# Two-layer transformer trunk: sequence mixers, residual layer norms, gated feed-forward blocks

A Trainium2 kernel in Tile, and a series of changes to it. Each change is traced through the code, then its result is given.

The kernel runs two layers over 256 tokens of width 2048, each a mixer, an output projection `out_proj` with a residual norm, and a gated feed-forward `ffn` whose chunks after the first two use a seven-product scheme. `load_half` brings weights in by DMA as `raw`, and ScalarE and VectorE split them into `whi` and `wlo`; `mm3` then sums three TensorE matmuls per 128-row slice into one PSUM bank. The split weights rotate over the pools listed in `rings`, and PSUM banks come from the tags `acc`, `tr`, `mx` and `un`. `mm_chunk` streams half by half, or with `tok_major` loads all halves first and finishes one token block before the next, so that the previous norm's `flip` can be stepped in between. Semaphores and slot releases are derived from the tile accesses; `high_priority`, `issue_after` and `keep_in_program_order` only steer the order.

## The inputs

The reference program's inputs, by name, type and shape:

~~~text
x: float32 [1, 256, 2048]
ab_w_in: float32 [1, 2048, 8192]
ab_w_out: float32 [1, 2048, 2048]
na_rpb: float32 [1, 8, 15, 31]
hg_lb_logits: float32 [1, 1024]
hg_norm_w: float32 [1, 1024]
cd_w_in: float32 [1, 2048, 2560]
cd_w_out: float32 [1, 2048, 2048]
pool_w: float32 [1, 4, 256, 256]
pool_scale: float32 [1, 1024]
d_q_norm: float32 [1, 128]
d_k_norm: float32 [1, 128]
ln_mix_g: float32 [2, 2048]
ln_mix_b: float32 [2, 2048]
ffn_w_gate: float32 [2, 2048, 5632]
ffn_w_up: float32 [2, 2048, 5632]
ffn_w_down: float32 [2, 5632, 2048]
ln_ffn_g: float32 [2, 2048]
ln_ffn_b: float32 [2, 2048]
~~~

## The kernel

This version passes the check below. Parts that the changes do not touch are left out, as marked.

~~~python
import math
from contextlib import ExitStack
import numpy as np
import concourse.bass as bass
import concourse.tile as tile
from concourse import mybir
from concourse._compat import with_exitstack
from concourse.masks import make_identity
F32 = mybir.dt.float32
F32R = mybir.dt.float32r
I32 = mybir.dt.int32
AF = mybir.ActivationFunctionType
ALU = mybir.AluOpType
PSUM = bass.MemoryType.PSUM
P = 128
T = 256
NT = T // P
D = 2048
KT = D // P
NCH = 512
HEADS = 8
HID = 5632
NHC = HID // NCH
GRID_W = 64
NA_COLS = 16
POOL_WINDOWS = (2, 4, 8, 16)
EDGE = max(POOL_WINDOWS) // 2
LEVELS = (1, 2, 4, 8, 16, 32, 64)
ALPHA = 4.0 ** 0.25
LN_EPS = 1e-5
RMS_EPS = 1e-6
QSCALE = 128 ** -0.5
FILL = -3.0e38
A_Q, A_K, A_V, H_Q, H_FF, H_FB, H_I, H_G = (8 * i for i in range(8))
def ab_plan():
    def chunk(kind, i):
        if kind in ("g", "v"):
            return [(H_G if kind == "g" else A_V) + 4 * i + a for a in range(4)]
        first, second = {"hgz": (H_FF, H_FB), "hgq": (H_Q, H_I), "qk": (A_Q, A_K)}[kind]
        return [first + 2 * i, first + 2 * i + 1, second + 2 * i, second + 2 * i + 1]
    return [((kind, i), chunk(kind, i)) for kind, i in AB_ORDER]
def cd_plan():
    return [
        ("kv", list(range(16, 20))),
        (("q", 0), list(range(8, 12))),
        (("q", 1), list(range(12, 16))),
        (("c", 0), list(range(0, 4))),
        (("c", 1), list(range(4, 8))),
    ]
AB_ORDER = (('hgz', 0), ('hgq', 0), ('hgz', 1), ('hgq', 1), ('g', 0), ('v', 0), ('qk', 0), ('qk', 1), ('hgz', 2), ('hgq', 2), ('hgz', 3), ('hgq', 3), ('v', 1), ('qk', 2), ('qk', 3), ('g', 1))
AB_OUT_GROUPS = (2, 0, 1, 3)
CD_OUT_GROUPS = (2, 0, 3, 1)
FIRST_STEP = 5
HELD = 6
FREE = 7
ROUNDS = (((2, 3), (0, 1)), ((4, 5), (2, 3)), ((6, 7), (4, 5)), ((8, 9), (6, 7)), ((10,), (8,)))
LAST = (9, 10)
SEVEN = (4, 5, 6, 7)
PLAIN = (0, 1, 2, 3)
GAPS = (2, 1, 1, 2)
@with_exitstack
def trunk(ctx: ExitStack, tc: tile.TileContext, a, out):
    nc = tc.nc
    mult, add, sub = ALU.mult, ALU.add, ALU.subtract
    cp = ctx.enter_context(tc.tile_pool(name="cp", bufs=1))
    wp = ctx.enter_context(tc.tile_pool(name="wp", bufs=1))
    ap_ = ctx.enter_context(tc.tile_pool(name="acts", bufs=1))
    sm = ctx.enter_context(tc.tile_pool(name="sm", bufs=4))
    banks = {}
    def open_banks(kind):
        if banks:
            banks["stack"].close()
        stack = ctx.enter_context(ExitStack())
        pool = stack.enter_context(tc.tile_pool(name="ps", bufs=1, space=PSUM, reuse_waits="tile"))
        banks.update(stack=stack, pool=pool, kind=kind)
    def bank(tag, bufs):
        return banks["pool"].tile([P, NCH], F32, tag=tag, name=tag, bufs=bufs)
    open_banks("uses")
    mhalf = cp.tile([P, 32], F32, name="mhalf")[:, :8]
    nc.gpsimd.memset(mhalf, -0.5)
    ident = cp.tile([P, P], F32, name="ident")
    make_identity(nc, ident)
    def acc():
        return bank("acc", 3 if banks["kind"] == "uses" else 4)
    def trp():
        return bank("tr", 2) if banks["kind"] == "uses" else bank("un", 4)
    def mxp():
        return bank("mx", 3)
    def transpose(o, src, eye):
        return nc.tensor.transpose(o, src, eye)
    def split(hi, lo, src):
        nc.scalar.copy(hi, src)
        return nc.vector.tensor_tensor(lo, src, hi.bitcast(F32), op=sub).ins
    pending = []
    rings = [(wp, 4)]
    turn = [0]
    def open_ring(pool, bufs):
        rings.append((pool, bufs))
        turn[0] = -12
    ahead = []
    held = [0]
    last_load = [None]
    low = []
    first = [True]
    idle_work = []
    def load_half(src, between=()):
        behind = ahead if held[0] > 0 else ()
        held[0] -= 1
        slots = [r for r in rings for _ in range(r[1])]
        pool, bufs = rings[0] if turn[0] < 0 else slots[turn[0] * 3 % len(slots) if len(slots) % 3 else turn[0] % len(slots)]
        turn[0] += 1
        with tc.high_priority(offset=400):
            raw = wp.tile([P, 2, NCH], F32, tag="raw", name="raw", bufs=4)
            hi = pool.tile([P, 2, NCH], F32R, tag="whi", name="whi", bufs=bufs)
            lo = pool.tile([P, 2, NCH], F32R, tag="wlo", name="wlo", bufs=bufs)
            parts = 1 + len(between)
            n = 2 // parts
            for i in range(parts):
# ... lines 119 to 125 left out
                with ExitStack() as order:
                    for ins in behind:
                        order.enter_context(tc.issue_after(ins))
                    low.append(split(hi[:, s, :], lo[:, s, :], raw[:, s, :]))
        return hi, lo
    def two(k):
        return k, k + 1
    later = []
    def half_done(n=1):
        for entry in list(later):
            entry[0] -= n
            if entry[0] <= 0:
                later.remove(entry)
                entry[1]()
    def mm_chunk(halves, lhs, outs, tok_major=False, after=None, before=None, seeded=False):
        n = len(halves)
        loaded = []
        def step():
            if next(pending[0], None) is None:
                pending.pop()
        def mms(i, tok, pin=False, kks=(0, 1)):
            hi, lo = loaded[i]
            for kk in kks:
                xh, xl = lhs(tok, halves[i][1][kk])
                to = halves[i][2] if len(halves[i]) > 2 else 0
                same = [j for j in range(n) if len(halves[j]) < 3 or halves[j][2] == to]
                first = i == same[0] and kk == 0
                last = i == same[-1] and kk == 1
                o = outs[tok][to] if len(halves[i]) > 2 else outs[tok]
                mm3(o, (xh, xl), (hi[:, kk, :], lo[:, kk, :]), first and not seeded, last, pin, skip_group_check=seeded)
        if tok_major:
            for i, half in enumerate(halves):
                src = half[0]
                if pending and i >= FREE:
                    held[0] = 1
                loaded.append(load_half(src))
            for tok in range(NT):
                for i in range(n):
                    if pending and i >= FIRST_STEP:
                        step()
                    mms(i, tok, True)
                    if pending and tok == 0:
                        held[0] = HELD
                while pending:
                    step()
                if after:
                    after(tok)
        else:
            for i, half in enumerate(halves):
                src = half[0]
                loaded.append(load_half(src, before(i) if before else ()))
                if i >= n // 2:
                    with tc.issue_after(low[-1]):
                        for work in idle_work[:2]:
                            work()
                    del idle_work[:2]
                for kks in ((0,), (1,)) if before and i == 0 else ((0, 1),):
                    for tok in range(NT):
                        mms(i, tok, kks=kks)
                half_done()
            if after:
                for tok in range(NT):
                    after(tok)
    def rstd_of(var, n, scale=None, eps=LN_EPS):
        r = sm.tile([P, 8], F32, tag="rstd", name="rstd", bufs=6)
        if scale is None:
            nc.vector.tensor_scalar(r[:, :n], var, eps, None, op0=add)
        else:
            nc.vector.tensor_scalar(r[:, :n], var, scale, eps, op0=mult, op1=add)
        nc.gpsimd.tensor_tensor(r[:, :n], r[:, :n], mhalf[:, :n], op=ALU.pow)
        return r
    def new_xT():
        xh = [ap_.tile([P, KT, P], F32R, tag=f"xTh{t}", name=f"xTh{t}") for t in range(NT)]
        xl = [ap_.tile([P, KT, P], F32R, tag=f"xTl{t}", name=f"xTl{t}") for t in range(NT)]
        return xh, xl
    def new_yT():
        yh = ap_.tile([P, 4, T], F32R, tag="yTh", name="yTh", bufs=4)
        yl = ap_.tile([P, 4, T], F32R, tag="yTl", name="yTl", bufs=4)
        return yh, yl
    def x_lhs(xT):
        return lambda tok, k: (xT[0][tok][:, k, :], xT[1][tok][:, k, :])
    def y_lhs(groups):
        def f(tok, k):
            g = groups[k // 4]
            s = slice(tok * P, (tok + 1) * P)
            return g[0][:, k % 4, s], g[1][:, k % 4, s]
        return f
    def transpose4(src, hi, lo, ahead_by=0):
        t = trp()
        for k in range(4):
            transpose(t[:, k * P : (k + 1) * P], src[:, k * P : (k + 1) * P], ident)
        v = t.rearrange("p (k t) -> p k t", k=4)
        with tc.high_priority(offset=ahead_by):
            return split(hi, lo, v)
    def split_tile(pool, shape, src, tag, bufs=1):
        hi = pool.tile(shape, F32R, tag=tag + "h", name=tag + "h", bufs=bufs)
        lo = pool.tile(shape, F32R, tag=tag + "l", name=tag + "l", bufs=bufs)
        if src is not None:
            split(hi, lo, src)
        return hi, lo
    def mm3(o, lhs, rhs, start, stop, pin=False, **more):
        for n, (a, b) in enumerate(((1, 0), (0, 0), (0, 1))):
            ins = nc.tensor.matmul(o, lhs[a], rhs[b], start=start and n == 0, stop=stop and n == 2, **more)
            if pin:
                tc.keep_in_program_order(ins)
    def at(pair, *ix):
        return pair[0][ix], pair[1][ix]
    def new_stats():
        return [sm.tile([P, 4, 6], F32, tag=f"st{t}", name=f"st{t}", bufs=1) for t in range(NT)]
    def residual_tools(res, gam, bet, betT, stats, defer=False):
        def seed(tok, n, psum, scale):
            with tc.high_priority(offset=400):
                nc.scalar.activation(psum, res[tok][:, n * NCH : (n + 1) * NCH], AF.Copy, scale=scale)
        def evac(tok, n, psum, keep=False):
            nc.vector.bn_stats(stats[tok][:, n, :], psum)
            if not keep:
                nc.scalar.copy(res[tok][:, n * NCH : (n + 1) * NCH], psum)
        def norm(tok, xT=None, out_rows=None, late={}):
            mv = sm.tile([P, 2], F32, tag="mv", name="mv", bufs=2)
            nc.vector.bn_aggr(mv, stats[tok])
            rstd = rstd_of(mv[:, 1:2], 1)
            def cols(j):
                s = slice(j * NCH, (j + 1) * NCH)
                return res[tok][:, s], gam[:, s], bet[:, s]
            def centre(j):
                r, g, _ = cols(j)
                return nc.vector.scalar_tensor_tensor(r, late.get(j, r), mv[:, 0:1], g, op0=sub, op1=mult)
            def scale(j):
                r, _, b = cols(j)
                return nc.vector.scalar_tensor_tensor(r, r, rstd[:, 0:1], b, op0=mult, op1=add)
            def store(j):
                nc.sync.dma_start(out_rows[tok * P : (tok + 1) * P, j * NCH : (j + 1) * NCH], cols(j)[0])
            if out_rows is None:
                for j in range(4):
                    dve = centre(j)
                for j in range(4):
                    r = cols(j)[0]
                    act = nc.scalar.activation(r, r, AF.Copy, scale=rstd[:, 0:1])
                ahead[:] = [dve.ins, act.ins]
                pending.append(flip(tok, xT))
            else:
                for j in (3, 0, 1):
                    tc.keep_in_program_order(centre(j))
                r, _, b = cols(3)
                nc.scalar.activation(r, r, AF.Copy, scale=rstd[:, 0:1])
                nc.gpsimd.tensor_tensor(r, r, b, op=add)
                for j in (0, 1, 2):
                    if j == 2:
                        tc.keep_in_program_order(centre(j))
                    tc.keep_in_program_order(scale(j))
                    store(j)
                store(3)
        def flip(tok, xT):
            for j in range(4):
                s = slice(j * NCH, (j + 1) * NCH)
                r = res[tok][:, s]
                with tc.high_priority(offset=1000):
                    t = mxp() if j % 2 else trp()
                    for k in range(4):
                        tc.keep_in_program_order(transpose(t[:, k * P : (k + 1) * P], r[:, k * P : (k + 1) * P], ident))
                    for part in range(2):
                        for k in range(4):
                            hi, lo = xT[0][tok][:, 4 * j + k, :], xT[1][tok][:, 4 * j + k, :]
                            tk, bk = t[:, k * P : (k + 1) * P], betT[:, 4 * j + k : 4 * j + k + 1]
                            if part == 0:
                                act = nc.scalar.activation(hi, tk, AF.Identity, bias=bk)
                            else:
                                dve = nc.vector.scalar_tensor_tensor(lo, tk, bk, hi.bitcast(F32), op0=add, op1=sub)
                if defer:
                    idle_work.append(lambda r=r, s=s: nc.vector.tensor_tensor(r, r, bet[:, s], op=add))
                else:
                    nc.gpsimd.tensor_tensor(r, r, bet[:, s], op=add)
                if j == 3:
                    ahead[:] = [dve.ins, act.ins]
                yield j
        return seed, evac, norm
    def load_gb(pool, i, which):
        g = pool.tile([P, D], F32, tag="gam", name="gam", bufs=1)
        b = pool.tile([P, D], F32, tag="bet", name="bet", bufs=1)
        nc.sync.dma_start(g, a[f"ln_{which}_g"][i : i + 1, :].to_broadcast([P, D]))
        nc.sync.dma_start(b, a[f"ln_{which}_b"][i : i + 1, :].to_broadcast([P, D]))
        bT = pool.tile([P, 64], F32, tag="betT", name="betT", bufs=1)[:, :KT]
        nc.sync.dma_start(bT, a[f"ln_{which}_bT"][i])
        return g, b, bT
    def out_proj(w, order, groups, res, gb):
        seed, evac, norm = residual_tools(res, *gb, new_stats(), True)
        lhs = y_lhs(groups)
        xT = new_xT()
        for n in range(4):
            outs = [acc() for _ in range(NT)]
            for tok in range(NT):
                seed(tok, n, outs[tok], ALPHA)
            halves = [(w[n, 2 * g + i], two(4 * g + 2 * i)) for g in order for i in range(2)]
            def after(tok):
                with tc.high_priority(offset=1000 if n == 3 else 0):
                    evac(tok, n, outs[tok], n == 3)
                    if n == 3:
                        norm(tok, xT, late={3: outs[tok]})
            mm_chunk(halves, lhs, outs, tok_major=(n == 3), after=after, seeded=True)
        return xT
    def forms_of(sp, xT, out):
        n = len(SEVEN)
        xs = sp.tile([P, NT, 2 * n, P], F32, tag="rs", name="xs", bufs=2)
        fs = sp.tile([P, 4, n, P], F32, tag="z", name="fs", bufs=1)
        yield
        for t in range(NT):
            s = slice(2 * SEVEN[0], 2 * SEVEN[0] + 2 * n)
            nc.vector.tensor_tensor(xs[:, t], xT[0][t][:, s, :].bitcast(F32), xT[1][t][:, s, :].bitcast(F32), op=add)
            yield
        x11, x12, x21, x22 = (xs[:, t, e : 2 * n : 2, :] for t in range(2) for e in range(2))
        e, f, g, h = (fs[:, i] for i in range(4))
        nc.vector.tensor_tensor(e, x22, x21, op=sub)
        nc.vector.tensor_tensor(f, e, x11, op=add)
        yield
        nc.vector.tensor_tensor(g, x11, x21, op=sub)
        nc.vector.tensor_tensor(h, x12, f, op=sub)
        yield
        hi, lo = split_tile(sp, [P, 4, n, P], fs, "fm")
        for i, p in enumerate(SEVEN):
            x = lambda t, k: (xT[0][t][:, k, :], xT[1][t][:, k, :])
            e, f, g, h = (at((hi, lo), slice(None), j, i) for j in range(4))
            out[p] = {"11": x(0, 2 * p), "12": x(0, 2 * p + 1), "22": x(1, 2 * p + 1), "e": e, "f": f, "g": g, "h": h}
    def load_seven(sp, src):
        with tc.high_priority(offset=400):
            raw = sp.tile([P, 4, NCH], F32, tag="rs", name="rs", bufs=2)
            hi = sp.tile([P, 4, NCH], F32R, tag="sh", name="sh", bufs=2)
            lo = sp.tile([P, 4, NCH], F32R, tag="sl", name="sl", bufs=2)
            zh = sp.tile([P, NCH], F32R, tag="zh", name="zh", bufs=4)
            zl = sp.tile([P, NCH], F32R, tag="zl", name="zl", bufs=4)
            z = sp.tile([P, 4, NCH], F32, tag="z", name="z", bufs=1)
            last_load[0] = nc.sync.dma_start(raw, src).ins
            nc.scalar.copy(hi[:, 0], raw[:, 0])
            nc.vector.tensor_tensor(z[:, :2], raw[:, 0:3:2], raw[:, 3:4].to_broadcast([P, 2, NCH]), op=add)
            nc.vector.tensor_tensor(z[:, 2], z[:, 0], raw[:, 2], op=add)
            nc.vector.tensor_tensor(z[:, 3], z[:, 2], raw[:, 1], op=add)
            nc.vector.tensor_tensor(lo[:, 0], raw[:, 0], hi[:, 0].bitcast(F32), op=sub)
            split(hi[:, 1:], lo[:, 1:], z[:, :3])
            split(zh, zl, z[:, 3])
        return lambda i: (hi[:, i, :], lo[:, i, :]), (zh, zl)
    BEGIN = ((0, "11", "c11"), (3, "f", "c12"), (1, "e", "c22"), (2, "g", "c21"))
    def unit(sp, w, lhs, forms, y, down, flips):
        def run(n):
            for _ in range(n):
                next(down, None)
        run(2)
        while flips:
            flips.pop(0)()
        b = {n: bank("un", 4) for n in ("c11", "c12", "c22", "c21")}
        edge = {}
        for i, (p, gap) in enumerate(zip(SEVEN, GAPS)):
# ... lines 376 to 378 left out
            if i == len(SEVEN) - 1:
                with tc.high_priority(offset=1000):
                    g0, g1 = (sp.tile([P, NCH], F32, tag=n, name=n, bufs=1) for n in ("g0", "g1"))
                    nc.scalar.copy(g0, b["c11"])
                    nc.vector.tensor_tensor(g1, b["c12"], g0, op=sub)
                    nc.vector.tensor_tensor(b["c12"], g1, b["c22"], op=sub)
# ... lines 385 to 389 left out
        def product(name, x, wt):
            left[name] -= 1
            mm3(b[name], x, wt, False, left[name] == 0, skip_group_check=True)
        for p, s in zip(PLAIN, SEVEN):
            hi, lo = load_half(w[s][:, 1:3])
# ... lines 395 to 398 left out
            for n, ks in ((0, (2 * p, 2 * p + 1)), (1, (2 * p + 1, 2 * p))):
                hi, lo = load_half(w[p][:, 2 * n : 2 * n + 2])
                for tok in range(NT):
                    for kk in range(2):
                        product(f"c{tok + 1}{n + 1}", lhs(tok, ks[kk]), (hi[:, kk, :], lo[:, kk, :]))
                half_done()
        with tc.high_priority(offset=1000):
            for tok in range(NT):
                g = sp.tile([P, NCH], F32, tag=f"g{tok}", name=f"g{tok}", bufs=1)
                nc.scalar.activation(g, b[f"c{tok + 1}1"], AF.Silu)
                nc.vector.tensor_tensor(g, g, b[f"c{tok + 1}2"], op=mult)
                s = slice(tok * P, (tok + 1) * P)
                flips.append(lambda g=g, s=s: transpose4(g, y[0][:, :, s], y[1][:, :, s], 1000))
    def down_steps(w, chunks, ys, res, start):
        lhs = y_lhs(ys)
        for n in range(4):
            outs = [acc() for _ in range(NT)]
            r = [res[tok][:, n * NCH : (n + 1) * NCH] for tok in range(NT)]
            fresh = start and n < 2
            if not fresh:
                with tc.high_priority(offset=400):
                    for tok in range(NT):
                        nc.scalar.activation(outs[tok], r[tok], AF.Copy, scale=ALPHA if start else 1.0)
            steps = [(c, ci, i) for ci, c in enumerate(chunks) for i in range(2)]
            for c, ci, i in steps:
                hi, lo = load_half(w[n, 2 * c + i])
                for tok in range(NT):
                    for kk in range(2):
                        begin = (c, i, kk) == (chunks[0], 0, 0)
                        end = (c, i, kk) == (chunks[-1], 1, 1)
                        x = lhs(tok, 4 * ci + 2 * i + kk)
                        mm3(outs[tok], x, (hi[:, kk, :], lo[:, kk, :]), fresh and begin, end, skip_group_check=not fresh)
                half_done()
                if (c, i) == (chunks[-1], 1):
                    for tok in range(NT):
                        if fresh:
                            nc.vector.scalar_tensor_tensor(r[tok], r[tok], ALPHA, outs[tok], op0=mult, op1=add)
                        else:
                            nc.scalar.copy(r[tok], outs[tok])
                yield
    def ffn(layer, xT, res, mix_pool, close_mix, keep, last):
        lhs = x_lhs(xT)
        w = a[f"gu{layer}"]
        def whole(c, first):
            gouts = [acc() for _ in range(NT)]
            sil = {}
            def silu(tok):
                if sps:
                    sil[tok] = sps[0].tile([P, NCH], F32, tag=f"g{tok}", name=f"g{tok}", bufs=1)
                else:
                    sil[tok] = mix_pool.tile([P, NCH], F32, tag="sil", name="sil", bufs=3)
                nc.scalar.activation(sil[tok], gouts[tok], AF.Silu)
            mm_chunk([(w[c, i][:, :2], (2 * i, 2 * i + 1)) for i in range(8)], lhs, gouts, tok_major=first, after=silu)
            uouts = [mxp() for _ in range(NT)]
            y = new_yT()
            def gated(tok):
                with tc.high_priority(offset=1000):
                    nc.vector.tensor_tensor(sil[tok], sil[tok], uouts[tok], op=mult)
                s = slice(tok * P, (tok + 1) * P)
                work = lambda: transpose4(sil[tok], y[0][:, :, s], y[1][:, :, s], 0 if first else 1000)
                if first:
                    later.append([4 + tok, work])
                else:
                    flips.append(work)
            mm_chunk([(w[c, i][:, 2:], (2 * i + 1, 2 * i)) for i in range(8)], lhs, uouts, after=gated)
            return y
        stack = ExitStack()
        forms, making, sps, flips = {}, [], [], []
        def make():
            with tc.issue_after(low[-1]):
                for _ in range(2):
                    if next(making[0], "end") == "end":
                        return
            later.append([1, make])
        def change_rooms():
            close_mix()
            sps.append(later_pool(stack, f"sp{layer}"))
            making.append(forms_of(sps[0], xT, forms))
            later.append([1, make])
        groups = {c: None for c in range(2)}
        groups[0] = whole(0, True)
        later.append([6, change_rooms])
        groups[1] = whole(1, False)
        open_banks("units")
        wd = a[f"down{layer}"]
        for units, chunks in ROUNDS:
            down = down_steps(wd, chunks, [groups[c] for c in chunks], res, chunks[0] == 0)
            for c in units:
                groups[c] = new_yT()
                unit(sps[0], w[c], lhs, forms, groups[c], down, flips)
        stack.close()
        open_banks("uses")
        cdp = None if last else keep("cdc")
        open_ring(keep(f"er{layer}"), 4)
        open_ring(later_pool(stack, f"e{layer}"), 3)
        turn[0] = 0
        fp = later_pool(stack, f"g{layer}")
        nxt = None if last else new_xT()
        stats = new_stats()
        seed, evac, _ = residual_tools(res, None, None, None, stats)
        yl = y_lhs([groups[c] for c in LAST])
        def some(ns, order):
            return [(wd[n, 2 * LAST[ci] + i], two(4 * ci + 2 * i), j) for ci, j, n in order for i in range(2)]
        def both(tok):
            for j in range(2):
                evac(tok, j, outs[tok][j])
        outs = [[acc(), None] for _ in range(NT)]
        for tok in range(NT):
            outs[tok][1] = mxp()
        for j in range(2):
            for tok in range(NT):
                seed(tok, j, outs[tok][j], 1.0)
        def before(i):
            if i == 2:
                while flips:
                    flips.pop(0)()
            return ()
        mm_chunk(some((0, 1), [(ci, j, j) for ci in range(2) for j in range(2)]), yl, outs, after=both, before=before, seeded=True)
        if cdp:
            consts.append(cdp)
        ends = [[None, None, acc(), mxp()] for _ in range(NT)]
        for j in (2, 3):
            for tok in range(NT):
                seed(tok, j, ends[tok][j], 1.0)
        norms = []
        def after(tok):
            if tok == 0:
                with tc.issue_after(last_load[0]):
                    norms.append(residual_tools(res, *load_gb(fp, layer, "ffn"), stats)[2])
            with tc.high_priority(offset=1000):
                for j in (2, 3):
                    evac(tok, j, ends[tok][j], True)
                norms[0](tok, nxt, out if last else None, {j: ends[tok][j] for j in (2, 3)})
        mm_chunk(some((2, 3), [(ci, j, j) for j in (2, 3) for ci in range(2)]), yl, ends, tok_major=True, after=after, seeded=True)
        rings.pop()
        stack.close()
        return nxt
    def attend(pool, probs, v_of):
        pts = []
        for p in probs:
            t = trp().rearrange("p (k q) -> p k q", k=NT)
            for kt in range(NT):
                for qt in range(NT):
                    transpose(t[:, kt, qt * P : (qt + 1) * P], p[:, qt, kt * P : (kt + 1) * P], ident)
            pts.append(split_tile(pool, [P, NT, T], t, "pt", 2))
        o = mxp().rearrange("p (h q) -> p h q", h=2)
        for h, pt in enumerate(pts):
# ... lines 546 to 548 left out
    def exp_rows(pool, src, nm):
        e = pool.tile([P, NT, T], F32, tag="e", name="e", bufs=2)
        z = sm.tile([P, NT], F32, tag="z", name="z")
        for qt in range(NT):
            nc.scalar.activation(e[:, qt, :], src[:, qt, :], AF.Exp, bias=nm[:, qt : qt + 1], accum_out=z[:, qt : qt + 1])
        rz = sm.tile([P, NT], F32, tag="rz", name="rz")
        nc.vector.reciprocal(rz, z)
        for qt in range(NT):
            nc.vector.tensor_scalar(e[:, qt, :], e[:, qt, :], rz[:, qt : qt + 1], None, op0=mult)
        return e
    def ab_mixer(mp, xT, yT):
        x0s = [None]
        def load_x(i):
# ... lines 562 to 564 left out
            if i != 1:
                x0s[0] = mp.tile([P, NT, 4, P], F32, tag=("nat", "nat", "att", "obn")[i // 2], name="x0", bufs=2 - i // 4)
# ... lines 567 to 569 left out
            def part(tok):
                with tc.high_priority(offset=400):
                    tc.keep_in_program_order(nc.sync.dma_start(x0[:, tok, r], a["xT"][tok, :, s, :]))
                    split(xT[0][tok][:, s, :], xT[1][tok][:, s, :], x0[:, tok, r])
# ... lines 574 to 578 left out
        masks = mp.tile([P, len(LEVELS) + 1, P], I32, name="masks", bufs=1)
        colmask = mp.tile([P, GRID_W], F32, name="colmask", bufs=1)
        normw = mp.tile([P, HEADS * P], F32, name="normw", bufs=1)
        lg, ex, rs, lbp, lb, om = (sm.tile([P, HEADS], F32, name=n, bufs=1) for n in ("lg", "ex", "rs", "lbp", "lb", "om"))
        def constants_in():
            first[0] = False
            with tc.issue_after(last_load[0]):
                nc.sync.dma_start(lg, a["lb_logits"])
# ... lines 587 to 593 left out
            nc.vector.tensor_tensor(lb, lbp, lbp, op=sub)
            nc.vector.tensor_scalar(om, lb, -1.0, 1.0, op0=mult, op1=add)
        lhs = x_lhs(xT)
        obn, hg, vn = {}, {}, {}
        def pair(tag, bufs=2):
            return mp.tile([P, 2, T], F32, tag=tag, name=tag, bufs=bufs)
        def nat(outs, scale=None):
            t = mp.tile([P, NT, NCH], F32, tag="nat", name="nat", bufs=2)
            for tok in range(NT):
                if scale is None:
                    nc.scalar.copy(t[:, tok, :], outs[tok])
                else:
                    nc.scalar.activation(t[:, tok, :256], outs[tok][:, :256], AF.Copy, scale=scale)
                    nc.scalar.copy(t[:, tok, 256:], outs[tok][:, 256:])
            return t
        def pairT(t, col):
            q = trp().rearrange("p (h t) -> p h t", h=2)
            for h in range(2):
                for tok in range(NT):
                    transpose(
                        q[:, h, tok * P : (tok + 1) * P], t[:, tok, col + h * P : col + (h + 1) * P], ident
                    )
            return q
        def hgz(i, outs):
            t = nat(outs)
            st = {}
            for d, col in (("f", 0), ("b", 256)):
# ... lines 621 to 625 left out
                for h in range(2):
                    c = 2 * i + h
                    nc.vector.tensor_scalar(f[:, h, :], sg[:, h, :], om[:, c : c + 1], lb[:, c : c + 1], op0=mult, op1=add)
                    nc.vector.tensor_scalar(k[:, h, :], k[:, h, :], om[:, c : c + 1], None, op0=mult)
                st["P" + d], st["k" + d] = f, k
            hg[i] = st
        def hgq(i, outs):
            st = hg.pop(i)
            Pf, Pb, kf, kb = st["Pf"], st["Pb"], st["kf"], st["kb"]
            t = mp.tile([P, NT, 256], F32, tag="nat", name="natq", bufs=2)
            v = mp.tile([P, NT, 256], F32, tag="hv", name="hv", bufs=1)
            for tok in range(NT):
                nc.scalar.copy(t[:, tok, :], outs[tok][:, :256])
                nc.scalar.copy(v[:, tok, :], outs[tok][:, 256:])
            z = pairT(t, 0)
            sg = pair("sg", 1)
# ... lines 642 to 644 left out
            Qf, Qb = pair("Qf", 1), pair("Qb", 1)
            nc.gpsimd.memset(Qf, 1.0)
            nc.gpsimd.memset(Qb, 1.0)
            att = mp.tile([P, 2, 4, P], F32, tag="att", name="att", bufs=1)
            def scores(kk, qq, cross):
                m = mxp().rearrange("p (g t) -> p g t", g=4)
                for h in range(2):
                    for s in range(NT):
                        r = 1 - s if cross else s
                        nc.tensor.matmul(
                            m[:, 2 * h + s, :],
                            kk[:, h, s * P : (s + 1) * P],
                            qq[:, h, r * P : (r + 1) * P],
                            start=True,
                            stop=True,
                        )
                return m
            def mask(l):
                return masks[:, l : l + 1, :].to_broadcast([P, 4, P])
            for l, m in enumerate(LEVELS + (P,)):
                def cut(x, which):
                    return x.rearrange("p h (b w m) -> p (h b) w m", w=2, m=m)[:, :, which, :]
                qq, kk = pair("qq"), pair("kk")
                nc.vector.tensor_tensor(cut(qq, 1), cut(q, 1), cut(Pf, 1), op=mult)
# ... lines 669 to 672 left out
                if l == 0:
                    nc.scalar.copy(att[:, 0], r)
                elif m == P:
                    nc.scalar.copy(att[:, 1], r)
                else:
                    nc.vector.copy_predicated(att[:, 0], mask(l), r)
                if m < P:
                    g = 2 * T // (2 * m)
                    def total(x, which, e):
                        return cut(x, which)[:, :, e : e + 1].to_broadcast([P, g, m])
                    nc.vector.tensor_tensor(cut(Qf, 0), cut(Qf, 0), total(Pf, 1, m - 1), op=mult)
# ... lines 684 to 700 left out
            ss = sm.tile([P, 4], F32, tag="ss", name="ss")
            j = mp.tile([P, P], F32, tag="junk", name="junk", bufs=1)
# ... lines 703 to 707 left out
            if i % 2 == 0:
                obn[i // 2] = mp.tile([P, NT, NCH], F32, tag="obn", name="obn", bufs=1)
# ... lines 710 to 723 left out
        def gate(j, outs):
            for tok in range(NT):
                sg = mp.tile([P, NCH], F32, tag="gsg", name="gsg", bufs=1)
                nc.scalar.activation(sg, outs[tok], AF.Sigmoid)
                nc.vector.tensor_tensor(sg, sg, outs[tok], op=mult)
                nc.vector.tensor_tensor(sg, sg, obn[j][:, tok, :], op=mult)
                s = slice(tok * P, (tok + 1) * P)
                transpose4(sg, yT[2 + j][0][:, :, s], yT[2 + j][1][:, :, s])
        def vals(j, outs):
            vn[j] = split_tile(mp, [P, NT, NCH], None, "av")
            for tok in range(NT):
                split(vn[j][0][:, tok, :], vn[j][1][:, tok, :], outs[tok])
        def natten(i, outs):
# ... lines 737 to 740 left out
            for h in range(2):
                bias = mp.tile([P, NT, T], F32, tag="bias", name="bias", bufs=2)
# ... lines 743 to 751 left out
            for h in range(2):
# ... lines 753 to 757 left out
                mx = sm.tile([P, NT], F32, tag="mx", name="mx")
# ... lines 759 to 769 left out
                nm = sm.tile([P, NT], F32, tag="nm", name="nm")
# ... lines 771 to 783 left out
    def cd_constants(pool):
        cc = pool.tile([P, NT, P], F32, name="cc", bufs=1)
        sn = pool.tile([P, NT, P], F32, name="sn", bufs=1)
# ... lines 787 to 789 left out
        for n in ("q", "k"):
            nw[n] = pool.tile([P, P], F32, name=f"nw{n}", bufs=1)
            nc.sync.dma_start(nw[n], a[f"d_{n}_norm"][0:1, :].to_broadcast([P, P]))
        nc.vector.tensor_scalar(nw["q"], nw["q"], QSCALE, None, op0=mult)
        pscale = pool.tile([P, 64], F32, name="pscale", bufs=1)[:, :8]
        nc.sync.dma_start(pscale, a["pool_scale"])
        rcount = pool.tile([P, 4, 2, EDGE], F32, name="rcount", bufs=1)
        nc.sync.dma_start(rcount, a["rcount"])
        band = pool.tile([P, 4, NT, T], F32R, name="band", bufs=1)
        for g in range(0, 4, 2):
            s = slice(g, g + 2)
            raw = wp.tile([P, 2, NT, T], F32, tag="raw", name="braw", bufs=4)
# ... lines 802 to 804 left out
    def cd_mixer(mp, consts, xT, yT):
        lhs = x_lhs(xT)
        st = {}
        def normed(src, nh, w, tok):
            ss = sm.tile([P, 4], F32, tag="ss", name="ss")
            j = mp.tile([P, P], F32, tag="junk", name="junk", bufs=1)
# ... lines 811 to 813 left out
            x = mp.tile([P, 4, P], F32, tag="rx", name="rx", bufs=2)
            for h in range(nh):
                nc.vector.scalar_tensor_tensor(x[:, h, :], src[:, h, :], rstd[:, h : h + 1], w, op0=mult, op1=mult)
            y = mp.tile([P, 4, P], F32, tag="ry", name="ry", bufs=1)
# ... lines 818 to 830 left out
        def kv(outs):
            v = split_tile(mp, [P, NT, 256], None, "dv")
            t = trp().rearrange("p (h t) -> p h t", h=2)
            for tok in range(NT):
                split(v[0][:, tok, :], v[1][:, tok, :], outs[tok][:, 256:])
                x = normed(outs[tok][:, :256].rearrange("p (h d) -> p h d", d=P), 2, nw["k"], tok)
                for h in range(2):
                    transpose(t[:, h, tok * P : (tok + 1) * P], x[:, h, :], ident)
            st["v"], st["kT"] = v, split_tile(mp, [P, 2, T], t, "dkT")
        def q(j, outs):
            qT = split_tile(mp, [P, 4, T], None, "dqT")
            for tok in range(NT):
                x = normed(outs[tok].rearrange("p (h d) -> p h d", d=P), 4, nw["q"], tok)
                t = trp().rearrange("p (h t) -> p h t", h=4)
                for h in range(4):
                    transpose(t[:, h, :], x[:, h, :], ident)
                split(qT[0][:, :, tok * P : (tok + 1) * P], qT[1][:, :, tok * P : (tok + 1) * P], t)
            return [lambda hp=hp: heads(j, qT, hp) for hp in range(2)]
        def heads(j, qT, hp):
            v, kT = st["v"], st["kT"]
            probs = []
            for h in range(2):
# ... lines 853 to 856 left out
                nm = sm.tile([P, NT], F32, tag="nm", name="nm")
# ... lines 858 to 861 left out
        def pool(j, outs):
# ... lines 863 to 865 left out
            for gg in range(2):
                g = 2 * j + gg
                pw = mp.tile([P, 2, T], F32, tag="pw", name="pw", bufs=2)
# ... lines 869 to 881 left out
                pt = mp.tile([P, 2, T], F32, tag="ppt", name="ppt", bufs=1)
# ... lines 883 to 899 left out
        for c, (kind, _) in enumerate(cd_plan()):
# ... lines 901 to 913 left out
            else:
                pool(kind[1], outs)
                while waiting:
                    waiting.pop()()
    xT = new_xT()
    yT = [new_yT() for _ in range(4)]
    with tc.tile_pool(name="wab", bufs=1) as wab:
        rings.append((wab, 2))
        with tc.tile_pool(name="ab", bufs=1) as mp:
            ab_mixer(mp, xT, yT)
    rings.pop()
    rp = ctx.enter_context(tc.tile_pool(name="res", bufs=1))
    res = [rp.tile([P, D], F32, name=f"res{t}") for t in range(NT)]
    for tok in range(NT):
        nc.sync.dma_start(res[tok], a["x"][tok * P : (tok + 1) * P, :])
    def later_pool(stack, name):
        return stack.enter_context(tc.tile_pool(name=name, bufs=1, reuse_waits="tile"))
    kept = ExitStack()
    def keep(name):
        return later_pool(kept, name)
    def layer_end(i, w, groups, yT, last):
        stack = ExitStack()
        open_ring(later_pool(stack, f"fr{i}"), 7 - 4 * i)
        fp = later_pool(stack, f"f{i}")
        def close():
            del rings[1:]
            stack.close()
            kept.close()
        xT = out_proj(w, groups, yT, res, load_gb(fp, i, "mix"))
        return ffn(i, xT, res, fp, close, keep, last)
# ... lines 944 to 946 left out
    with tc.tile_pool(name="cd", bufs=1, reuse_waits="tile") as mp:
# ... lines 948 to 950 left out
def constants():
# ... lines 952 to 957 left out
    colmask = np.tile(np.where(inside, 0.0, FILL), (2, 1)).astype(np.float32)
# ... lines 959 to 979 left out
    return {
# ... lines 981 to 983 left out
        "rcount": np.tile(rcount, (P, 1, 1, 1)),
# ... lines 985 to 987 left out
def pieces(w, blocks=None):
    k, n = w.shape
    if blocks is None:
        v = w.reshape(k // 256, 2, P, n // NCH, NCH).transpose(3, 0, 2, 1, 4)
    else:
        v = w.reshape(k // 256, 2, P, n // P, P)[:, :, :, blocks, :]
        v = v.reshape(k // 256, 2, P, n // NCH, NCH).transpose(3, 0, 2, 1, 4)
    return np.ascontiguousarray(v)
def pairs(gate, up):
    g, u = (w.reshape(KT // 2, 2, P, w.shape[1] // NCH, NCH).transpose(3, 0, 2, 1, 4) for w in (gate, up))
    return np.ascontiguousarray(np.concatenate([g, u[:, :, :, ::-1]], axis=3))
# ... lines 999 to 1030 left out
def build(nc, arrays):
    args = {}
    for name, v in arrays.items():
        t = nc.dram_tensor(name, v.shape, mybir.dt.from_np(v.dtype), kind="ExternalInput")
        args[name[3:]] = t.ap()
    out = nc.dram_tensor("out", (T, D), F32, kind="ExternalOutput").ap()
    with tile.TileContext(nc, schedule_with_timeline_sim=True) as tc:
        trunk(tc, args, out)
def kernel(**inputs):
    import concourse.bacc as bacc
    from concourse.bass_utils import run_bass_kernel_spmd
    arrays = layout(inputs)
    nc = bacc.Bacc("TRN2", target_bir_lowering=False, num_devices=1, dynamic_dma_scratch_size=1024)
    build(nc, arrays)
    r = run_bass_kernel_spmd(nc, [arrays], core_ids=[0])
    return r.results[0]["out"].reshape(1, T, D)
~~~

## The check

Each version is built for the chip and then run in the instruction-level simulator with its race detector on. The run must end, and the outputs must be finite and agree with the reference within bounds. A version can fail by a data race (a PSUM bank conflict among them), a semaphore race, a deadlock, NaN or inf, wrong values, a read of memory that it has not written, or a refusal by the build. The simulator fills memory that was never written with NaN and refuses most reads of bytes that still belong to an earlier tile. Tile gives a tile its slot at its first write; tiles of one tag take their slots in the order in which the code first writes them, while other ready work may be reordered; a deadlock over slots is found when the kernel is built.

## Change 1, to the kernel above

~~~diff
--- before.py
+++ after.py
@@ -294,7 +294,7 @@
                 if defer:
                     idle_work.append(lambda r=r, s=s: nc.vector.tensor_tensor(r, r, bet[:, s], op=add))
                 else:
-                    nc.gpsimd.tensor_tensor(r, r, bet[:, s], op=add)
+                    nc.vector.tensor_tensor(r, r, bet[:, s], op=add)
                 if j == 3:
                     ahead[:] = [dve.ins, act.ins]
                 yield j
~~~

This change moves the add of `bet` into `r`, in the branch of `flip` taken without `defer`, from `nc.gpsimd` to `nc.vector`. Two things are to be checked: whether the in-place write to `r` still comes after the transposes that read it, and whether `bet` still holds its slot when an add from a `flip` left in `pending` past `stack.close()` reads it.

In `flip`, four `transpose` calls read `r` into `t`, four `activation` and four `scalar_tensor_tensor` calls read `t`, and the add writes `r` last. Semaphores are derived from tile accesses, so a write of `r` waits for the four TensorE reads whichever engine makes it. The `xT` slices are built from `t`, not from `r`. The transposes therefore see `r` without `bet`, and the in-place write follows them.

`after(1)` runs behind `while pending: step()`, so `norm` appends `flip(1)` when nothing in that `mm_chunk` can step it. `stack.close()` comes next, with four adds untraced. `bet` lies in `fp`, opened by `later_pool` with `reuse_waits="tile"`. A tile's release depends on all its accessors, including those traced after the pool closes, so a later tile over these bytes waits for the four vector adds. Each add writes `res`, whose pool stays open, and asks for no slot. `bet` is intact when it is read.

Verdict: it passes the check.

Result: the version passed the check.

## Change 2, on top of change 1

~~~diff
--- before.py
+++ after.py
@@ -236,10 +236,15 @@
         def seed(tok, n, psum, scale):
             with tc.high_priority(offset=400):
                 nc.scalar.activation(psum, res[tok][:, n * NCH : (n + 1) * NCH], AF.Copy, scale=scale)
-        def evac(tok, n, psum, keep=False):
-            nc.vector.bn_stats(stats[tok][:, n, :], psum)
-            if not keep:
-                nc.scalar.copy(res[tok][:, n * NCH : (n + 1) * NCH], psum)
+        def evac(tok, n, psum, seeded, keep=False):
+            r = res[tok][:, n * NCH : (n + 1) * NCH]
+            if not seeded:
+                nc.vector.scalar_tensor_tensor(r, r, ALPHA, psum, op0=mult, op1=add)
+                nc.vector.bn_stats(stats[tok][:, n, :], r)
+            else:
+                nc.vector.bn_stats(stats[tok][:, n, :], psum)
+                if not keep:
+                    nc.scalar.copy(r, psum)
         def norm(tok, xT=None, out_rows=None, late={}):
             mv = sm.tile([P, 2], F32, tag="mv", name="mv", bufs=2)
             nc.vector.bn_aggr(mv, stats[tok])
@@ -314,14 +319,15 @@
         for n in range(4):
             outs = [acc() for _ in range(NT)]
             for tok in range(NT):
-                seed(tok, n, outs[tok], ALPHA)
+                if n == 3:
+                    seed(tok, n, outs[tok], ALPHA)
             halves = [(w[n, 2 * g + i], two(4 * g + 2 * i)) for g in order for i in range(2)]
             def after(tok):
                 with tc.high_priority(offset=1000 if n == 3 else 0):
-                    evac(tok, n, outs[tok], n == 3)
+                    evac(tok, n, outs[tok], n == 3, n == 3)
                     if n == 3:
                         norm(tok, xT, late={3: outs[tok]})
-            mm_chunk(halves, lhs, outs, tok_major=(n == 3), after=after, seeded=True)
+            mm_chunk(halves, lhs, outs, tok_major=(n == 3), after=after, seeded=(n == 3))
         return xT
     def forms_of(sp, xT, out):
         n = len(SEVEN)
@@ -501,7 +507,7 @@
             return [(wd[n, 2 * LAST[ci] + i], two(4 * ci + 2 * i), j) for ci, j, n in order for i in range(2)]
         def both(tok):
             for j in range(2):
-                evac(tok, j, outs[tok][j])
+                evac(tok, j, outs[tok][j], True)
         outs = [[acc(), None] for _ in range(NT)]
         for tok in range(NT):
             outs[tok][1] = mxp()
@@ -509,9 +515,8 @@
             for tok in range(NT):
                 seed(tok, j, outs[tok][j], 1.0)
         def before(i):
-            if i == 2:
-                while flips:
-                    flips.pop(0)()
+            if i in (2, 3):
+                flips.pop(0)()
             return ()
         mm_chunk(some((0, 1), [(ci, j, j) for ci in range(2) for j in range(2)]), yl, outs, after=both, before=before, seeded=True)
         if cdp:
@@ -527,7 +532,7 @@
                     norms.append(residual_tools(res, *load_gb(fp, layer, "ffn"), stats)[2])
             with tc.high_priority(offset=1000):
                 for j in (2, 3):
-                    evac(tok, j, ends[tok][j], True)
+                    evac(tok, j, ends[tok][j], True, True)
                 norms[0](tok, nxt, out if last else None, {j: ends[tok][j] for j in (2, 3)})
         mm_chunk(some((2, 3), [(ci, j, j) for j in (2, 3) for ci in range(2)]), yl, ends, tok_major=True, after=after, seeded=True)
         rings.pop()
~~~

This change drops the seed for the first three column groups of `out_proj`, adds the scaled residual in `evac` instead, and emits the last two `flips` one each at halves 2 and 3. Two things are to be checked: whether each unseeded group starts its PSUM sum afresh and counts `ALPHA` times `res` exactly once, and whether `flips` holds exactly two entries, both emitted before any matmul reads their `yT` tiles.

For `n` below 3 `mm_chunk` gets `seeded=False`, so the first matmul of `mm3` at half 0, `kk` 0 has `start=True`. Each `outs[tok]` is a bank of its own, [128, 512] fp32; that matmul overwrites all 512 columns and the token's other 47 accumulate. `evac` then stores `r` times `ALPHA` plus `psum` and takes `bn_stats` from `r`. Group 3 keeps its `ALPHA` seed, and `norm` reads it through `late={3: outs[tok]}`. The two `evac` calls in `ffn` pass `True` and keep the seeded path. Each group counts the scaled residual once.

`whole(0, True)` queues its transposes in `later`; `whole(1, False)` appends two to `flips`. Every `unit` empties the list, then appends two, so after chunk 10 exactly two remain, both writing `groups[10]`. `before(2)` and `before(3)` are evaluated ahead of `mms` for those halves. `some` places `groups[9]` in halves 0 to 3 and `groups[10]` in halves 4 to 7. Both pops find an entry, and both writes are traced before half 4 reads them.

Verdict: it passes the check.

Result: the version passed the check.

## Change 3, on top of change 2

~~~diff
--- before.py
+++ after.py
@@ -299,14 +299,14 @@
                 if defer:
                     idle_work.append(lambda r=r, s=s: nc.vector.tensor_tensor(r, r, bet[:, s], op=add))
                 else:
-                    nc.vector.tensor_tensor(r, r, bet[:, s], op=add)
+                    nc.gpsimd.tensor_tensor(r, r, bet[:, s], op=add)
                 if j == 3:
                     ahead[:] = [dve.ins, act.ins]
                 yield j
         return seed, evac, norm
-    def load_gb(pool, i, which):
+    def load_gb(pool, i, which, shift=None):
         g = pool.tile([P, D], F32, tag="gam", name="gam", bufs=1)
-        b = pool.tile([P, D], F32, tag="bet", name="bet", bufs=1)
+        b = (shift or pool).tile([P, D], F32, tag="bet", name="bet", bufs=1)
         nc.sync.dma_start(g, a[f"ln_{which}_g"][i : i + 1, :].to_broadcast([P, D]))
         nc.sync.dma_start(b, a[f"ln_{which}_b"][i : i + 1, :].to_broadcast([P, D]))
         bT = pool.tile([P, 64], F32, tag="betT", name="betT", bufs=1)[:, :KT]
@@ -495,7 +495,8 @@
         stack.close()
         open_banks("uses")
         cdp = None if last else keep("cdc")
-        open_ring(keep(f"er{layer}"), 4)
+        shift = None if last else keep("shift")
+        open_ring(keep(f"er{layer}"), 4 if last else 3)
         open_ring(later_pool(stack, f"e{layer}"), 3)
         turn[0] = 0
         fp = later_pool(stack, f"g{layer}")
~~~

This change returns the `bet` add in `flip` to `nc.gpsimd`, gives `load_gb` an optional `shift`, opens a `shift` pool, and cuts the kept ring to three buffers when not `last`. Two things are to be checked: whether `load_half` can rotate over the shorter `rings` without a wait over slots that never ends, and whether `bet`, still allocated from `fp`, holds its slot until the last `flip` reads it.

`turn[0] = 0` follows the opening of the rings, and the two closing chunks of `ffn` load 8 halves each, so `turn[0]` is 16 when `rings.pop()` leaves `wp` with 4 slots and the kept ring with 3. `flip(1)` is still in `pending`, only the `tok_major` branch calls `step`, and the next mixer reads what that flip writes; its first chunk thus runs `tok_major`. It loads all 8 halves (`KT` is 16, two slices each) before any matmul.

With 7 slots the index is `turn[0] * 3 % len(slots)`: 6, 2, 5, 1, 4, 0, 3, 6. Indices 4 to 6 are the kept ring, so halves 0, 2, 4 and 7 go there, four `whi` tiles for 3 slots. Half 7 waits for half 0, 2 or 4 to be released. Their last readers are token 1 matmuls, pinned behind token 0's matmul on half 7, which needs half 7's `whi`. The circle closes.

`bet` is no part of it: `load_gb(fp, layer, "ffn")` passes no `shift`, and its release waits for every `flip` add.

Verdict: it deadlocks.

Result: the version deadlocked.

~~~text
DeadlockException: Deadlock detected!
Tile whi_10261 (needed by I-10264, InstTensorCopy from kernel.py::92) is waiting for a slot of tag 'whi' (without tag= or offset=, a tile's tag is its name) of pool 'er0' (bufs=3); all of that tag's slots are held by whi_10219, whi_10231, whi_10243.
Tile raw_10539 (needed by I-10542, InstDMACopy from kernel.py::122) is waiting for a slot of tag 'raw' (without tag= or offset=, a tile's tag is its name) of pool 'wp' (bufs=4); all of that tag's slots are held by raw_10260, raw_10485, raw_10503, raw_10521.
If the tiles on a line above must be live at the same time, raise bufs= for their tag or give some of them another tag.
  line 1050, in kernel: build(nc, arrays)
  line 1043, in build: with tile.TileContext(nc, schedule_with_timeline_sim=True) as tc:
~~~

## Change 4, on top of change 2

~~~diff
--- before.py
+++ after.py
@@ -304,9 +304,9 @@
                     ahead[:] = [dve.ins, act.ins]
                 yield j
         return seed, evac, norm
-    def load_gb(pool, i, which):
+    def load_gb(pool, i, which, shift=None):
         g = pool.tile([P, D], F32, tag="gam", name="gam", bufs=1)
-        b = pool.tile([P, D], F32, tag="bet", name="bet", bufs=1)
+        b = (shift or pool).tile([P, D], F32, tag="bet", name="bet", bufs=1)
         nc.sync.dma_start(g, a[f"ln_{which}_g"][i : i + 1, :].to_broadcast([P, D]))
         nc.sync.dma_start(b, a[f"ln_{which}_b"][i : i + 1, :].to_broadcast([P, D]))
         bT = pool.tile([P, 64], F32, tag="betT", name="betT", bufs=1)[:, :KT]
@@ -495,7 +495,8 @@
         stack.close()
         open_banks("uses")
         cdp = None if last else keep("cdc")
-        open_ring(keep(f"er{layer}"), 4)
+        shift = None if last else keep("shift")
+        open_ring(keep(f"er{layer}"), 4 if last else 3)
         open_ring(later_pool(stack, f"e{layer}"), 3)
         turn[0] = 0
         fp = later_pool(stack, f"g{layer}")
@@ -529,7 +530,7 @@
         def after(tok):
             if tok == 0:
                 with tc.issue_after(last_load[0]):
-                    norms.append(residual_tools(res, *load_gb(fp, layer, "ffn"), stats)[2])
+                    norms.append(residual_tools(res, *load_gb(fp, layer, "ffn", shift), stats, not last)[2])
             with tc.high_priority(offset=1000):
                 for j in (2, 3):
                     evac(tok, j, ends[tok][j], True, True)
~~~

This change places the non-last `ffn` layer's `bet` in a kept `shift` pool, cuts the kept ring by one buffer, and defers the `bet` adds to `idle_work`. Two things are to be checked: whether every deferred add is emitted before `out_proj` reads `res` and before `kept.close()`, and whether `load_half` can rotate over the shorter `rings` without a deadlock over slots.

With `defer` true, `flip` appends eight adds to `idle_work`, four per token. The streaming branch of `mm_chunk` emits two at each of halves 4 to 7, eight per chunk. The `n` = 0 chunk of `out_proj` takes that branch, and `res` is first read there by `evac` after the loop, since `seed` runs only at `n == 3`. `kept.close()` runs in `change_rooms`, queued after `whole(0, True)`. The adds are emitted in time.

After `rings.pop()` 4 slots of `wp` and 3 of the kept ring remain, and `turn[0]` is 16 after two chunks of 8 halves. `flip(1)` waits in `pending`, which only the `tok_major` branch steps, so the next mixer's first chunk is `tok_major` and loads 8 halves before its matmuls. The indices modulo 7 are 6, 2, 5, 1, 4, 0, 3, 6: halves 0, 2, 4 and 7 fall in the kept ring.

Half 7's `whi` needs a slot of half 0, 2 or 4. Those stay held until token 1's matmuls, pinned behind token 0's matmul on half 7. Neither can advance.

Verdict: it deadlocks.

Result: the version deadlocked.

~~~text
DeadlockException: Deadlock detected!
Tile whi_10257 (needed by I-10260, InstTensorCopy from kernel.py::92) is waiting for a slot of tag 'whi' (without tag= or offset=, a tile's tag is its name) of pool 'er0' (bufs=3); all of that tag's slots are held by whi_10215, whi_10227, whi_10239.
Tile raw_10531 (needed by I-10534, InstDMACopy from kernel.py::122) is waiting for a slot of tag 'raw' (without tag= or offset=, a tile's tag is its name) of pool 'wp' (bufs=4); all of that tag's slots are held by raw_10256, raw_10477, raw_10495, raw_10513.
If the tiles on a line above must be live at the same time, raise bufs= for their tag or give some of them another tag.
  line 1050, in kernel: build(nc, arrays)
  line 1043, in build: with tile.TileContext(nc, schedule_with_timeline_sim=True) as tc:
~~~

## Change 5, on top of change 2

~~~diff
--- before.py
+++ after.py
@@ -319,8 +319,7 @@
         for n in range(4):
             outs = [acc() for _ in range(NT)]
             for tok in range(NT):
-                if n == 3:
-                    seed(tok, n, outs[tok], ALPHA)
+                seed(tok, n, outs[tok], ALPHA)
             halves = [(w[n, 2 * g + i], two(4 * g + 2 * i)) for g in order for i in range(2)]
             def after(tok):
                 with tc.high_priority(offset=1000 if n == 3 else 0):
~~~

This change makes `out_proj` call `seed` for all four column groups, while `mm_chunk` and `evac` still treat only the last as seeded. Two things are to be checked: whether the first matmul of each of the other groups overwrites the seed in `outs[tok]` over its whole width, and whether `evac` then leaves `ALPHA` times `res` in the sum exactly once.

For `n` 0 to 2 `seed` lets ScalarE write `ALPHA` times `res` over `outs[tok]`. The first matmul on that tile, half 0 and `kk` 0, has `start` equal to `first and not seeded`, true, and its output is [128, 512], a whole bank on all 128 partitions. The Trainium skill's page "PSUM — Partial Sum Buffer" states that such a matmul clears the bank's written bits and overwrites its outputs. It touches the bytes of the seed, so it is ordered after it. No column of the seed survives.

`evac` gets `n == 3` as `seeded`. For the lower groups it multiplies `r` by `ALPHA` and adds `psum`; in `out_proj` only that group's own `evac` changes those columns before `norm`, so one scaled residual enters. Group 3 has no `start`: its matmuls add onto the seed, the bits being set by earlier full-width matmuls, and `norm` reads the bank through `late`. The dead seeds add no tile: two per group from three `acc` banks, each freed by its own group's `evac`.

Verdict: it passes the check.

Result: the version passed the check.

## Change 6, to the kernel above

~~~diff
--- before.py
+++ after.py
@@ -314,7 +314,8 @@
         for n in range(4):
             outs = [acc() for _ in range(NT)]
             for tok in range(NT):
-                seed(tok, n, outs[tok], ALPHA)
+                if n == 3:
+                    seed(tok, n, outs[tok], ALPHA)
             halves = [(w[n, 2 * g + i], two(4 * g + 2 * i)) for g in order for i in range(2)]
             def after(tok):
                 with tc.high_priority(offset=1000 if n == 3 else 0):
~~~

This change makes `out_proj` call `seed` only for the last column group, with `seeded=True` still passed to `mm_chunk` for all four. Two things are to be checked: whether the first matmul into `outs[tok]` of each other group finds PSUM contents that it may rightly accumulate onto, and whether what `evac` copies into `res` for those groups includes `ALPHA` times the old residual.

`mm_chunk` is still called with `seeded=True`, so `first and not seeded` is false and none of the 48 matmuls per token has `start`. For `n` 0 to 2 no `seed` runs, which makes a matmul the first access to `outs[tok]`. The tag `acc` has 3 banks in the pool opened at the top of `trunk`, and `out_proj` draws eight tiles from it, so banks arrive with earlier `acc` sums in them. By the Trainium skill's page "PSUM — Partial Sum Buffer", a matmul without the flag adds wherever an earlier matmul left the written bit set. The first matmul of group 0 thus reads, as its addend, bytes that still belong to an earlier `acc` tile. The simulator refuses that read; a chip would add the stale sum.

`evac` takes `bn_stats` from `psum` and copies `psum` over `res`. Without the seed, no operand carries `ALPHA` times the old residual, so columns 0 to 1535 lose it. This second fault appears only after `evac`; the first matmul comes earlier and stops the run.

Verdict: it reads memory that it has not written, or goes out of bounds.

Result: the version read memory that it had not written, or went out of bounds.

~~~text
RuntimeError: Attempt to read data for psum tensor acc_3824 (id: 117) accessed memory that's potentially conflicting with
  - acc_3376 (line 77, id: 105)
~~~
